# A change to a kernel

A Trainium2 kernel in Tile. Each change is traced through the code before it is run; then its result is given, and at the end why.

## The inputs

From the reference program:

~~~python
D_MODEL = 1024
BATCH = 1
SEQ = 512
DEPTH = 1
N_Q_HEADS = 16
N_KV_HEADS = 4
HEAD_DIM = 64
WINDOW = 128
ATTN_BLOCK = 128
ATTN_Q = N_Q_HEADS * HEAD_DIM
ATTN_KV = N_KV_HEADS * HEAD_DIM
SSM_EXPAND = 2
D_INNER = SSM_EXPAND * D_MODEL
SSM_HEAD_DIM = 64
N_SSM_HEADS = D_INNER // SSM_HEAD_DIM
N_SSM_GROUPS = 4
HEADS_PER_GROUP = N_SSM_HEADS // N_SSM_GROUPS
D_STATE = 128
CONV_WIDTH = 4
CHUNK = 128
CONV_DIM = D_INNER + 2 * N_SSM_GROUPS * D_STATE
OFF_Q = 0
OFF_K = OFF_Q + ATTN_Q
OFF_V = OFF_K + ATTN_KV
OFF_Z = OFF_V + ATTN_KV
OFF_XBC = OFF_Z + D_INNER
OFF_DT = OFF_XBC + CONV_DIM
OFF_GA = OFF_DT + N_SSM_HEADS
OFF_GS = OFF_GA + D_MODEL
D_IN_PROJ = OFF_GS + D_MODEL
D_FF = 2816
FFN_RES_WEIGHT = 0.5
LN_EPS = 1e-5
RMS_EPS = 1e-5
DEEPNORM_ALPHA = (2.0 * DEPTH) ** 0.25
DEEPNORM_BETA = (8.0 * DEPTH) ** -0.25
kernel_name = "hybrid_swa_sink_ssd_macaron_deepnorm"
_first_inputs = setup_inputs
_narrow_inputs = setup_inputs
~~~

The reference program's inputs, by name, type and shape:

~~~text
x: float32 [1, 512, 1024]
ffn1_w_gate: float32 [1, 1024, 2816]
ffn1_w_up: float32 [1, 1024, 2816]
ffn1_w_down: float32 [1, 2816, 1024]
ln1_g: float32 [1, 1024]
ln1_b: float32 [1, 1024]
w_in: float32 [1, 1024, 8736]
conv_w: float32 [1, 4, 3072]
conv_b: float32 [1, 3072]
dt_bias: float32 [1, 32]
a_log: float32 [1, 32]
d_skip: float32 [1, 32]
ssm_norm_w: float32 [1, 2048]
sinks: float32 [1, 16]
w_attn_branch: float32 [1, 1024, 1024]
w_ssm_branch: float32 [1, 2048, 1024]
w_out: float32 [1, 1024, 1024]
ln2_g: float32 [1, 1024]
ln2_b: float32 [1, 1024]
ffn2_w_gate: float32 [1, 1024, 2816]
ffn2_w_up: float32 [1, 1024, 2816]
ffn2_w_down: float32 [1, 2816, 1024]
ln3_g: float32 [1, 1024]
ln3_b: float32 [1, 1024]
~~~

## The kernel

This version passes the check below.

~~~python
import math
from contextlib import ExitStack
import concourse.bass as bass
import concourse.tile as tile
from concourse import mybir
from concourse._compat import with_exitstack
from concourse.masks import make_identity
F32 = mybir.dt.float32
F32R = mybir.dt.float32r
AF = mybir.ActivationFunctionType
ALU = mybir.AluOpType
P = 128
NT = 4
SEQ = 512
DM = 1024
DFF = 2816
NFF = DFF // P
NKV = 4
HD = 64
NG = 4
HPG = 8
NH = 32
OFF_K = 1024
OFF_V = 1280
OFF_Z = 1536
OFF_XBC = 3584
OFF_DT = 6656
OFF_GA = 6688
OFF_GS = 7712
ALPHA = 2.0 ** 0.25
LN_EPS = 1e-5
RMS_EPS = 1e-5
MASKED = -3.0e38
@with_exitstack
def hybrid_layer(
    ctx: ExitStack,
    tc: tile.TileContext,
    x, f1g, f1u, f1d, ln1g, ln1b, w_in, conv_w, conv_b, dt_bias, a_log, d_skip, norm_w, sinks,
    w_attn, w_ssm, w_out, ln2g, ln2b, f2g, f2u, f2d, ln3g, ln3b, out,
):
    nc = tc.nc
    x, out = x[0], out[0]
    f1g, f1u, f1d, f2g, f2u, f2d = (w[0] for w in (f1g, f1u, f1d, f2g, f2u, f2d))
    w_in, w_attn, w_ssm, w_out = (w[0] for w in (w_in, w_attn, w_ssm, w_out))
    keep = ctx.enter_context(tc.tile_pool(name="keep", bufs=1))
    wp = ctx.enter_context(tc.tile_pool(name="wp", bufs=4))
    psum = ctx.enter_context(tc.tile_pool(name="psum", bufs=4, space=bass.MemoryType.PSUM))
    dram = ctx.enter_context(tc.tile_pool(name="dram", bufs=1, space=bass.MemoryType.DRAM))
    def acc(name="acc"):
        return psum.tile([P, 512], F32, tag="acc", name=name)
    def sm(name="sm"):
        return psum.tile([P, 512], F32, tag="sm", name=name)
    def f(ap):
        return ap.bitcast(F32)
    heads = keep.tile([P, 3, NH], F32, name="heads")
    dtB, aB, dB = (heads[:, i] for i in range(3))
    ident = keep.tile([P, P], F32, name="ident")
    make_identity(nc, ident)
    ones = keep.tile([P, P], F32, name="ones")
    nc.vector.memset(ones, 1.0)
    upper = keep.tile([P, P], F32, name="upper")
    nc.gpsimd.affine_select(upper, ones, [[1, P]], ALU.is_ge, 0.0, base=0, channel_multiplier=-1)
    lower = keep.tile([P, P], F32, name="lower")
    nc.gpsimd.affine_select(lower, ones, [[-1, P]], ALU.is_gt, 0.0, base=0, channel_multiplier=1)
    lower_r = keep.tile([P, P], F32R, name="lower_r")
    nc.vector.tensor_copy(lower_r, lower)
    quarter = keep.tile([P, P], F32, name="quarter")
    nc.vector.tensor_scalar_mul(quarter, upper, 0.25)
    band = keep.tile([P, 2, P], F32, name="band")
    nc.vector.memset(band, 0.0)
    nc.gpsimd.affine_select(band[:, 0], band[:, 0], [[1, P]], ALU.is_gt, MASKED, base=0, channel_multiplier=-1)
    nc.gpsimd.affine_select(band[:, 1], band[:, 1], [[-1, P]], ALU.is_ge, MASKED, base=0, channel_multiplier=1)
    cols = keep.tile([P, 128], F32, name="cols")
    mhalf = cols[:, 120:124]
    nc.vector.memset(mhalf, -0.5)
    xT = keep.tile([P, 8, 2, SEQ], F32R, name="xT")
    x1d = dram.tile([SEQ, DM], F32, name="x1d")
    x2d = dram.tile([SEQ, DM], F32, name="x2d")
    m1d = dram.tile([8, P, SEQ], F32, name="m1d")
    gad = dram.tile([8, P, SEQ], F32, name="gad")
    gsd = dram.tile([8, P, SEQ], F32, name="gsd")
    def split_w(raw, n, shape, pool=None, own=0):
        h = (pool or wp).tile([P, 1024], F32R, tag="wh", name="wh", bufs=own or 4)
        l = (pool or wp).tile([P, 1024], F32R, tag="wl", name="wl", bufs=own or 4)
        nc.scalar.copy(h[:, :n], raw[:, :n])
        nc.vector.tensor_tensor(l[:, :n], raw[:, :n], f(h[:, :n]), ALU.subtract)
        a = shape[0]
        return (h[:, :n].rearrange("p (a b) -> p a b", a=a), l[:, :n].rearrange("p (a b) -> p a b", a=a))
    def fetch_w(*srcs):
        raw = wp.tile([P, 1024], F32, tag="raw", name="raw", bufs=3)
        a = srcs[0].shape[1]
        b = sum(s.shape[2] for s in srcs)
        rv = raw[:, :a * b].rearrange("p (a b) -> p a b", a=a)
        at = 0
        for s in srcs:
            nc.sync.dma_start(rv[:, :, at:at + s.shape[2]], s)
            at += s.shape[2]
        return raw, a * b, (a, b)
    def load_w(*srcs, pool=None, own=0):
        return split_w(*fetch_w(*srcs), pool=pool, own=own)
    def wcols(w, r0, nk, c0, n):
        return w[r0:r0 + nk * P, c0:c0 + n].rearrange("(k p) c -> p k c", p=P)
    cur = {}
    def mm3(ps, lh, ll, rh, rl, start, stop):
        nc.tensor.matmul(ps, lh, rh, start=start, stop=False)
        nc.tensor.matmul(ps, lh, rl, start=False, stop=False)
        cur["mm"] = nc.tensor.matmul(ps, ll, rh, start=False, stop=stop)
    def gemm_T(w, act, kk, col=0, ps=None, tok=slice(0, SEQ)):
        ps = ps or acc()
        wh, wl = w
        n = len(kk)
        for i, k in enumerate(kk):
            mm3(ps[:, tok], wh[:, i, col:col + P], wl[:, i, col:col + P], act[:, k, 0, tok], act[:, k, 1, tok], i == 0, i == n - 1)
        return ps
    def row_bcast(pool, vec, n, name):
        t = pool.tile([P, n], F32, name=name)
        nc.gpsimd.dma_start(t, vec.partition_broadcast(P))
        return t
    def split_act(dst, ps):
        a = nc.scalar.copy(dst[0], ps)
        b = nc.vector.tensor_tensor(dst[1], ps, f(dst[0]), ALU.subtract)
        return a.ins, b.ins
    def to_xT(t, b, r):
        ps = sm()
        for j in range(4):
            nc.tensor.transpose(ps[:, j * P:(j + 1) * P], r[:, j * P:(j + 1) * P], ident)
        d = xT[:, 4 * b:4 * b + 4]
        split_act((d[:, :, 0, t * P:(t + 1) * P], d[:, :, 1, t * P:(t + 1) * P]), ps.rearrange("p (j t) -> p j t", j=4))
    def norm_scale(sts, t, st, eps):
        mv = sts[:, 64 + 16 * t:80 + 16 * t]
        nc.vector.bn_aggr(mv[:, 0:2], st)
        nc.vector.tensor_scalar_add(mv[:, 2:3], mv[:, 1:2], eps)
        nc.gpsimd.tensor_tensor(mv[:, 3:4], mv[:, 2:3], mhalf[:, 0:1], ALU.pow)
        return mv[:, 0:1], mv[:, 3:4]
    def down(act, w, n_k, tail, own, scale, res, pool, gB, bB, eps, then):
        pss = [[None] * NT, [None] * NT]
        n2 = n_k // 2
        def mms(half, kk, w2, t):
            for j in range(2):
                k = 2 * kk + j
                tok = slice(t * P, (t + 1) * P)
                ps = pss[half][t]
                mm3(ps, act[:, k, 0, tok], act[:, k, 1, tok], w2[0][:, j], w2[1][:, j], k == 0, k == n_k - 1)
        tw = pool
        rs = []
        sts = pool.tile([P, P], F32, name="sts")
        for t in range(NT):
            r = pool.tile([P, DM], F32, name="r", bufs=4)
            nc.gpsimd.dma_start(r, res[t * P:(t + 1) * P, :])
            rs.append((r, sts[:, 16 * t:16 * t + 12].rearrange("p (a b) -> p a b", a=2)))
        def residual(half, t):
            r, st = rs[t]
            hs = slice(half * 512, half * 512 + 512)
            nc.vector.scalar_tensor_tensor(r[:, hs], pss[half][t], scale, r[:, hs], ALU.mult, ALU.add)
            nc.vector.bn_stats(st[:, half], r[:, hs])
        for half in range(2):
            pss[half] = [(sm if half == 0 else acc)(f"dn{half}{t}") for t in range(NT)]
            n_tail = tail if half == 1 else 0
            for kk in range(n2 - n_tail):
                w2 = load_w(wcols(w, kk * 256, 2, half * 512, 512))
                for t in range(NT):
                    mms(half, kk, w2, t)
            if half == 0:
                for t in range(NT):
                    residual(0, t)
        ws = [load_w(wcols(w, kk * 256, 2, 512, 512), pool=tw if i < own else None, own=own if i < own else 0)
              for i, kk in enumerate(range(n2 - tail, n2))]
        for t in range(NT):
            for i, w2 in enumerate(ws):
                mms(1, n2 - tail + i, w2, t)
            residual(1, t)
            r, st = rs[t]
            mu, rstd = norm_scale(sts, t, st, eps)
            for half in range(2):
                hs = slice(half * 512, half * 512 + 512)
                nc.vector.scalar_tensor_tensor(r[:, hs], r[:, hs], mu, gB[:, hs], ALU.subtract, ALU.mult)
                nc.vector.scalar_tensor_tensor(r[:, hs], r[:, hs], rstd, bB[:, hs], ALU.mult, ALU.add)
                then(t, half, r[:, hs])
    def ffn(wg, wu, wd, g, b, res, then, early=0, first=(), aside=None):
        with tc.tile_pool(name="ffn", bufs=1) as pool:
            gB = row_bcast(pool, g[0], DM, "gB")
            bB = row_bcast(pool, b[0], DM, "bB")
            hT = pool.tile([P, NFF, 2, SEQ], F32R, name="hT")
            pairs = {}
            def gate_up(i, toks):
                if i not in pairs:
                    ws = first if first and i == 0 else [load_w(wcols(w, 0, 8, i * P, P)) for w in (wg, wu)]
                    pairs[i] = [(w2, acc()) for w2 in ws]
                for w2, ps in pairs[i]:
                    gemm_T(w2, xT, range(8), ps=ps, tok=toks)
            for i in range(NFF):
                if early and i == 0:
                    for j in range(1):
                        gate_up(j, slice(0, early * P))
                gate_up(i, slice(early * P, SEQ) if early and i < 1 else slice(0, SEQ))
                pg, pu = (ps for _, ps in pairs.pop(i))
                t = pool.tile([P, SEQ], F32, tag="t", name="t", bufs=3)
                ins = nc.scalar.activation(t, pg, AF.Tanh, scale=0.5).ins
                if aside and i == 4:
                    aside(pool, ins)
                nc.vector.scalar_tensor_tensor(t, t, 1.0, pg, ALU.add, ALU.mult)
                nc.vector.tensor_tensor(t, t, pu, ALU.mult)
                split_act((hT[:, i, 0], hT[:, i, 1]), t)
            down(hT, wd, NFF, 4, 1, 0.25 / ALPHA, res, pool, gB, bB, LN_EPS / ALPHA ** 2, then)
    nc.scalar.activation(mhalf[:, 1:2], mhalf[:, 0:1], AF.Tanh)
    with tc.tile_pool(name="start", bufs=1) as pool:
        raw = fetch_w(wcols(f1g, 0, 8, 0, P))
        rs = []
        for k in range(8):
            rs.append(pool.tile([P, NT, P], F32, name="r0", bufs=8))
            nc.sync.dma_start(rs[k], x[:, k * P:(k + 1) * P].rearrange("(t p) c -> p t c", p=P))
        raw2 = fetch_w(wcols(f1u, 0, 8, 0, P))
        first = [split_w(*raw)]
        for k in range(8):
            ps = sm()
            for t in range(NT):
                nc.tensor.transpose(ps[:, t * P:(t + 1) * P], rs[k][:, t], ident)
            a, b = split_act((xT[:, k, 0], xT[:, k, 1]), ps)
        with tc.issue_after(a), tc.issue_after(b):
            first.append(split_w(*raw2))
    def small_operands(pool, ins):
        rows = pool.tile([P, 2, P], F32, tag="t", name="rows", bufs=3)
        nc.gpsimd.dma_start(rows[:96, 0], conv_w[0].rearrange("w (t p) -> (w t) p", p=P))
        nc.gpsimd.dma_start(rows[:24, 1], conv_b[0].rearrange("(t p) -> t p", p=P))
        for t, v in ((dtB, dt_bias), (aB, a_log), (dB, d_skip)):
            nc.gpsimd.dma_start(t, v[0].partition_broadcast(P))
        ps = sm()
        nc.tensor.transpose(ps[:, :96], rows[:96, 0], ident[:96, :96])
        nc.tensor.transpose(ps[:, 96:120], rows[:24, 1], ident[:24, :24])
        with tc.issue_after(ins):
            nc.scalar.copy(cols[:, :120], ps[:, :120])
            nc.scalar.activation(aB, aB, AF.Exp)
            nc.scalar.mul(aB, aB, -2.0)
            nc.scalar.mul(dB, dB, 0.5)
    def after(d):
        def then(t, half, r):
            nc.sync.dma_start(d[t * P:(t + 1) * P, half * 512:half * 512 + 512], r)
            to_xT(t, half, r)
        return then
    ffn(f1g, f1u, f1d, ln1g, ln1b, x, after(x1d), first=first, aside=small_operands)
    with tc.tile_pool(name="mix", bufs=1) as mix:
        dtv = mix.tile([P, NT, NH], F32, name="dtv")
        cst = {}
        def conv_tile(tl, pool):
            w = load_w(wcols(w_in, 0, 8, OFF_XBC + tl * P, P))
            ps = gemm_T(w, xT, range(8))
            if tl < 16:
                ct = mix.tile([P, SEQ], F32, name="ct", bufs=3)
            else:
                ct = pool.tile([P, SEQ], F32, name="BT" if tl < 20 else "CT")
            nc.scalar.activation(ct, ps, AF.Identity, bias=cols[:, 96 + tl:97 + tl], scale=cols[:, 72 + tl:73 + tl])
            for d in (1, 2, 3):
                i = (3 - d) * 24 + tl
                nc.vector.scalar_tensor_tensor(ct[:, d:], ps[:, :SEQ - d], cols[:, i:i + 1], ct[:, d:], ALU.mult, ALU.add)
            th = mix.tile([P, SEQ], F32, name="th", bufs=2)
            nc.scalar.activation(th, ct, AF.Tanh, scale=0.5)
            nc.vector.scalar_tensor_tensor(ct, th, 1.0, ct, ALU.add, ALU.mult)
            if tl < 16:
                g, i = tl // 4, tl % 4
                if i == 0:
                    cst["x", g] = pool.tile([P, NT, 512], F32, name="xn")
                dst = cst["x", g][:, :, i * P:(i + 1) * P]
            elif tl < 20:
                cst["B", tl - 16] = ct
                cst["Bn", tl - 16] = pool.tile([P, NT, P], F32, name="Bn")
                dst = cst["Bn", tl - 16]
            else:
                cst["C", tl - 20] = ct
                return
            def turn():
                ps = sm()
                for c in range(NT):
                    nc.tensor.transpose(ps[:, c * P:(c + 1) * P], ct[:, c * P:(c + 1) * P], ident)
                nc.scalar.copy(dst, ps.rearrange("p (c n) -> p c n", c=NT))
            return turn
        def z_tiles(g, pool):
            pss = []
            def part(k2):
                if k2 == 0:
                    pss.extend(acc("z") for _ in range(NT))
                w2 = load_w(wcols(w_in, k2 * 256, 2, OFF_Z + g * 512, 512))
                for t in range(NT):
                    tok = slice(t * P, (t + 1) * P)
                    for j in range(2):
                        k = 2 * k2 + j
                        mm3(pss[t], xT[:, k, 0, tok], xT[:, k, 1, tok], w2[0][:, j], w2[1][:, j], k == 0, k == 7)
                if k2 < 3:
                    return
                for t in range(NT):
                    zs = pool.tile([P, 512], F32, name="zs", bufs=4)
                    nc.scalar.activation(zs, pss[t], AF.Tanh, scale=0.5)
                    nc.vector.scalar_tensor_tensor(zs, zs, 1.0, pss[t], ALU.add, ALU.mult)
                    cst["z", g, t] = zs
            return [lambda k2=k2: part(k2) for k2 in range(4)]
        def xbc(g, pool):
            order = [4 * g + i for i in range(4)] + [16 + g, 20 + g]
            return [lambda tl=tl: conv_tile(tl, pool) for tl in order]
        def weave(mains, side=(), steps=0, first=0, free=0):
            side, done, late = iter(side), 0, []
            for i, m in enumerate(mains):
                nxt = m()
                with tc.issue_after(cur["mm"].ins):
                    if len(late) == 2:
                        fn = late.pop(0)
                        if fn:
                            fn()
                    late.append(nxt)
                    while done < steps * (i + 1 - first) // (len(mains) - first - free) and done < steps:
                        next(side, None)
                        done += 1
            for fn in late:
                if fn:
                    fn()
            for _ in side:
                pass
        with tc.tile_pool(name="attn", bufs=1) as ap:
            vs = ap.tile([P, NT, 2, 256], F32R, name="vs")
            kparts = [(0, 3), (3, 3), (6, 2)]
            wv = [load_w(wcols(w_in, k0 * P, n, OFF_V, 256), wcols(w_in, k0 * P, n, OFF_DT, NH)) for k0, n in kparts]
            for t in range(NT):
                ps = acc("vdt")
                tok = slice(t * P, (t + 1) * P)
                for (k0, n), w2 in zip(kparts, wv):
                    for j in range(n):
                        k = k0 + j
                        mm3(ps[:, :288], xT[:, k, 0, tok], xT[:, k, 1, tok], w2[0][:, j], w2[1][:, j], k == 0, k == 7)
                split_act((vs[:, t, 0], vs[:, t, 1]), ps[:, :256])
                nc.vector.tensor_tensor(dtv[:, t], ps[:, 256:288], dtB, ALU.add)
            dth = mix.tile([P, NT, NH], F32, name="dth")
            dA = mix.tile([P, NT, NH], F32, name="dA")
            dAr = mix.tile([P, 2, NT, NH], F32R, name="dAr")
            dec = mix.tile([P, 3, NT, NH], F32, name="dec")
            tmp = ap.tile([P, 4, NT, NH], F32, tag="ta", name="tmp", bufs=2)
            e, s, s2, q = (tmp[:, i] for i in range(4))
            nc.vector.scalar_tensor_tensor(e, dtv, -1.0, dtv, ALU.mult, ALU.max)
            nc.scalar.activation(e, e, AF.Exp, scale=-1.0)
            nc.vector.tensor_scalar_add(s, e, 2.0)
            nc.vector.reciprocal(s, s)
            nc.vector.tensor_tensor(s, s, e, ALU.mult)
            nc.vector.tensor_tensor(s2, s, s, ALU.mult)
            nc.vector.tensor_scalar_mul(q, s2, 1.0 / 17.0)
            for d in (15, 13, 11, 9, 7, 5, 3):
                nc.vector.scalar_tensor_tensor(q, q, 1.0 / d, s2, ALU.add, ALU.mult)
            nc.vector.scalar_tensor_tensor(q, q, 1.0, s, ALU.add, ALU.mult)
            nc.vector.tensor_scalar(dth, dtv, 0.0, 0.5, ALU.max, ALU.mult)
            nc.vector.tensor_tensor(dth, dth, q, ALU.add)
            nc.vector.tensor_tensor(dA, dth, aB.unsqueeze(1).broadcast_to([P, NT, NH]), ALU.mult)
            nc.vector.tensor_copy(dAr[:, 0], dA)
            nc.vector.tensor_tensor(dAr[:, 1], dA, f(dAr[:, 0]), ALU.subtract)
            ps = sm()
            dAf = dA.rearrange("p c h -> p (c h)")
            for i, m in enumerate((upper, lower, ones)):
                nc.tensor.matmul(ps[:, i * P:(i + 1) * P], m, dAf, start=True, stop=True)
            decf = dec.rearrange("p a c h -> p (a c h)")
            nc.scalar.activation(decf, ps[:, :384], AF.Exp)
            nc.vector.tensor_scalar_mul(decf[:, :256], decf[:, :256], 0.5)
            kT = ap.tile([P, NKV, 2, SEQ], F32R, name="kT")
            aT = ap.tile([P, 8, 2, SEQ], F32R, name="aT")
            qTs = {}
            def k_tile(i):
                ps = gemm_T(load_w(wcols(w_in, 0, 8, OFF_K + i * P, P)), xT, range(8))
                for j in range(2):
                    s_, o_ = slice(j * 64, j * 64 + 64), slice(64 - j * 64, 128 - j * 64)
                    g = 2 * i + j
                    nc.scalar.copy(kT[s_, g, 0], ps[s_])
                    nc.vector.tensor_tensor(kT[s_, g, 1], ps[s_], f(kT[s_, g, 0]), ALU.subtract)
                    nc.scalar.copy(kT[o_, g, 0], ps[s_])
                    nc.vector.tensor_copy(kT[o_, g, 1], f(kT[s_, g, 1]))
            def q_tile(i):
                g = i // 2
                if i % 2 == 0:
                    qTs[g] = ap.tile([P, 2, 2, SEQ], F32R, name="qT", bufs=2)
                ps = gemm_T(load_w(wcols(w_in, 0, 8, i * P, P)), xT, range(8))
                split_act((qTs[g][:, i % 2, 0], qTs[g][:, i % 2, 1]), ps)
            def attention():
                units = [(g, t) for g in range(NKV) for t in range(NT)]
                st = {}
                smls = ap.tile([P, 4, 8, 4], F32, name="smls")
                sinkB = smls[:, 3].rearrange("p a b -> p (a b)")[:, :16]
                nc.gpsimd.dma_start(sinkB, sinks[0].partition_broadcast(P))
                def scores(u):
                    g, t = u
                    tok = slice(t * P, (t + 1) * P)
                    nk = 1 if t == 0 else 2
                    ks = slice((t + 1 - nk) * P, (t + 1) * P)
                    pr = ap.tile([P, 4, 2 * P], F32, name="pr", bufs=2)
                    s3 = 4 * g + t
                    sml = smls[:, s3 % 3]
                    mx, nm, rs, es, rc = (sml[:, i] for i in range(5))
                    sink = sinkB[:, 4 * g:4 * g + 4]
                    bandv = band.rearrange("p a b -> p (a b)")[:, (2 - nk) * P:]
                    pss = [sm().rearrange("p (a b) -> p a b", a=2) for _ in range(2)]
                    for i in range(2):
                        for hh in range(2):
                            pp = slice(hh * 64, hh * 64 + 64)
                            q_, k_ = qTs[g][pp, i, :, tok], kT[pp, g, :, ks]
                            mm3(pss[hh][:, i, :nk * P], q_[:, 0], q_[:, 1], k_[:, 0], k_[:, 1], True, True)
                    for h in range(4):
                        nc.vector.tensor_tensor_reduce(
                            out=pr[:, h, :nk * P], in0=pss[h % 2][:, h // 2, :nk * P], in1=bandv, op0=ALU.add, op1=ALU.max,
                            scale=1.0, scalar=MASKED, accum_out=mx[:, h:h + 1])
                    nc.vector.scalar_tensor_tensor(nm, mx, 0.125, sink, ALU.mult, ALU.max)
                    nc.vector.tensor_tensor(es, sink, nm, ALU.subtract)
                    nc.vector.tensor_scalar_mul(nm, nm, -1.0)
                    for h in range(4):
                        nc.scalar.activation(pr[:, h, :nk * P], pr[:, h, :nk * P], AF.Exp, bias=nm[:, h:h + 1],
                                             scale=0.125, accum_out=rs[:, h:h + 1])
                    nc.scalar.activation(es, es, AF.Exp)
                    nc.vector.tensor_tensor(rc, rs, es, ALU.add)
                    nc.vector.reciprocal(rc, rc)
                    for h in range(4):
                        nc.vector.tensor_scalar_mul(pr[:, h, :nk * P], pr[:, h, :nk * P], rc[:, h:h + 1])
                    st[u] = (pr, nk)
                def turn(u):
                    pr, nk = st[u]
                    pts = []
                    for b in range(nk):
                        ps = sm()
                        for h in range(4):
                            nc.tensor.transpose(ps[:, h * P:(h + 1) * P], pr[:, h, b * P:(b + 1) * P], ident)
                        pt = ap.tile([P, 2, 4 * P], F32R, name="pt", bufs=3)
                        split_act((pt[:, 0], pt[:, 1]), ps)
                        pts.append(pt)
                    st[u] = pts
                def values(u):
                    g, t = u
                    pts = st.pop(u)
                    ps = sm()
                    nk = len(pts)
                    for b in range(nk):
                        v_ = vs[:, t + 1 - nk + b, :, g * HD:(g + 1) * HD]
                        mm3(ps[:HD], v_[:, 0], v_[:, 1], pts[b][:, 0], pts[b][:, 1], b == 0, b == nk - 1)
                    d = aT[:, 2 * g:2 * g + 2, :, t * P:(t + 1) * P]
                    pv = ps[:HD].rearrange("p (i j q) -> p i j q", i=2, j=2)
                    split_act((d[:HD, :, 0], d[:HD, :, 1]), pv[:, :, 0])
                    odd = ap.tile([HD, 2, P], F32R, name="odd", bufs=2)
                    split_act((odd, d[HD:, :, 1]), pv[:, :, 1])
                    nc.scalar.copy(d[HD:, :, 0], pv[:, :, 1])
                n = len(units)
                for s_ in range(n + 2):
                    if s_ < n:
                        scores(units[s_])
                    if 0 <= s_ - 2 < n:
                        values(units[s_ - 2])
                    if 0 <= s_ - 1 < n:
                        turn(units[s_ - 1])
                    yield
            def gate_tile(j):
                ps = gemm_T(load_w(wcols(w_in, 0, 8, OFF_GA + j * P, P)), xT, range(8))
                ta = ap.tile([P, SEQ], F32, tag="ta", name="ta", bufs=2)
                nc.scalar.activation(ta, ps, AF.Tanh, scale=0.5)
                nc.gpsimd.dma_start(gad[j], ta)
            def y_attn_tile(j):
                ps = gemm_T(load_w(wcols(w_attn, 0, 8, j * P, P)), aT, range(8))
                ta = ap.tile([P, SEQ], F32, tag="ta", name="ta", bufs=2)
                nc.gpsimd.dma_start(ta, gad[j])
                nc.vector.scalar_tensor_tensor(ta, ta, 1.0, ps, ALU.add, ALU.mult)
                nc.gpsimd.dma_start(m1d[j], ta)
            k_tile(0)
            q_tile(0)
            q_tile(1)
            k_tile(1)
            side = attention()
            mains = [lambda i=i: q_tile(i) for i in range(2, 8)] + xbc(0, mix)
            mains += [lambda j=j: gate_tile(j) for j in range(8)]
            weave(mains, side, 18, 0, 2)
            for j in range(8):
                y_attn_tile(j)
        with tc.tile_pool(name="ssd", bufs=1) as sp:
            ysum = sp.tile([P, 8, SEQ], F32, name="ysum")
            def ssd(g):
                uT = sp.tile([P, 4, 2, SEQ], F32R, name="uT", bufs=1)
                cst["u", g] = uT
                xn, BT, CT, Bn = cst["x", g], cst["B", g], cst["C", g], cst["Bn", g]
                hs = slice(g * HPG, (g + 1) * HPG)
                normB = sp.tile([P, 512], F32, name="normB", bufs=1)
                nc.gpsimd.dma_start(normB, norm_w[0, g * 512:(g + 1) * 512].partition_broadcast(P))
                def hb(ap):
                    return ap.unsqueeze(2).broadcast_to([P, HPG, HD])
                def hv(ap):
                    return ap.rearrange("p (h d) -> p h d", h=HPG)
                st = [{} for _ in range(NT)]
                def lead(c):
                    st[c]["ud"] = []
                    for q4 in range(2):
                        ud = sp.tile([P, 2, 4, P], F32R, name="ud", bufs=2)
                        h0 = g * HPG + 4 * q4
                        for i in range(2):
                            nc.gpsimd.tensor_tensor(
                                ud[:, i], upper.unsqueeze(1).broadcast_to([P, 4, P]),
                                f(dAr[:, i, c, h0:h0 + 4]).unsqueeze(2).broadcast_to([P, 4, P]), ALU.mult)
                        st[c]["ud"].append(ud)
                def decays(c):
                    tok = slice(c * P, (c + 1) * P)
                    segs = []
                    for ud in st[c]["ud"]:
                        ps = sm()
                        udv = ud.rearrange("p i h l -> p i (h l)")
                        nc.tensor.matmul(ps, lower_r, udv[:, 0], start=True, stop=False)
                        nc.tensor.matmul(ps, lower_r, udv[:, 1], start=False, stop=True)
                        seg = sp.tile([P, 4, P], F32, name="seg", bufs=4)
                        nc.scalar.activation(seg.rearrange("p h l -> p (h l)"), ps, AF.Exp)
                        segs.append(seg)
                    pcb = sm()
                    nc.tensor.matmul(pcb[:, :P], BT[:, tok], CT[:, tok], start=True, stop=True)
                    cb = sp.tile([P, P], F32, name="cb", bufs=2)
                    nc.vector.tensor_tensor(cb, pcb[:, :P], quarter, ALU.mult)
                    for seg in segs:
                        nc.vector.tensor_tensor(seg, seg, cb.unsqueeze(1).broadcast_to([P, 4, P]), ALU.mult)
                    xdt = sp.tile([P, 512], F32, name="xdt", bufs=2)
                    nc.vector.tensor_tensor(hv(xdt), hv(xn[:, c]), hb(dth[:, c, hs]), ALU.mult)
                    yx = sp.tile([P, 512], F32, name="yx", bufs=2)
                    nc.gpsimd.tensor_tensor(hv(yx), hv(xn[:, c]), hb(dB[:, hs]), ALU.mult)
                    xds = None
                    if c + 1 < NT:
                        xds = sp.tile([P, 512], F32, name="xds", bufs=1)
                        nc.gpsimd.tensor_tensor(hv(xds), hv(xdt), hb(dec[:, 1, c, hs]), ALU.mult)
                    st[c].update(segs=segs, xdt=xdt, yx=yx, xds=xds)
                def products(c):
                    tok = slice(c * P, (c + 1) * P)
                    segs, xdt, yx, xds = (st[c][k] for k in ("segs", "xdt", "yx", "xds"))
                    py = sm()
                    for h in range(HPG):
                        nc.tensor.matmul(py[:, h * HD:(h + 1) * HD], segs[h // 4][:, h % 4], xdt[:, h * HD:(h + 1) * HD],
                                         start=True, stop=True)
                    nc.vector.tensor_tensor(yx, yx, py, ALU.add)
                    if c > 0:
                        prev = st[c]["prev"]
                        po = sm()
                        nc.tensor.matmul(po, CT[:, tok], prev, start=True, stop=True)
                        yo = sp.tile([P, 512], F32, name="yo", bufs=1)
                        nc.vector.tensor_tensor(hv(yo), hv(po), hb(dec[:, 0, c, hs]), ALU.mult)
                        nc.vector.tensor_tensor(yx, yx, yo, ALU.add)
                    if c + 1 < NT:
                        pst = sm()
                        nc.tensor.matmul(pst, Bn[:, c], xds, start=True, stop=True)
                        new = sp.tile([P, 512], F32, name="prev", bufs=2)
                        if c == 0:
                            nc.vector.tensor_copy(new, pst)
                        else:
                            nc.gpsimd.tensor_tensor(hv(new), hv(prev), hb(dec[:, 2, c, hs]), ALU.mult)
                            nc.vector.tensor_tensor(new, new, pst, ALU.add)
                        st[c + 1]["prev"] = new
                    nc.vector.tensor_tensor(yx, yx, cst.pop(("z", g, c)), ALU.mult)
                    rs = sp.tile([P, P], F32, name="rs", bufs=2)
                    sq = sp.tile([P, 512], F32, name="yo", bufs=1)
                    nc.scalar.activation(sq, yx, AF.Square, accum_out=rs[:, 0:1])
                    nc.vector.tensor_scalar(rs[:, 0:1], rs[:, 0:1], 1.0 / 512.0, 4.0 * RMS_EPS, ALU.mult, ALU.add)
                    nc.gpsimd.tensor_tensor(rs[:, 1:2], rs[:, 0:1], mhalf[:, 0:1], ALU.pow)
                    nc.vector.scalar_tensor_tensor(yx, yx, rs[:, 1:2], normB, ALU.mult, ALU.mult)
                def turn(c):
                    tok = slice(c * P, (c + 1) * P)
                    yx = st[c]["yx"]
                    ps = sm()
                    for i in range(4):
                        nc.tensor.transpose(ps[:, i * P:(i + 1) * P], yx[:, i * P:(i + 1) * P], ident)
                    split_act((uT[:, :, 0, tok], uT[:, :, 1, tok]), ps.rearrange("p (i t) -> p i t", i=4))
                lead(0)
                yield
                for c in range(NT + 1):
                    if c < NT:
                        decays(c)
                        yield
                    if c > 0:
                        turn(c - 1)
                    if c < NT:
                        products(c)
                        if c + 1 < NT:
                            lead(c + 1)
                        yield
            def w_ssm_tiles(g, done):
                def two(j2):
                    w = load_w(wcols(w_ssm, g * 512, 4, j2 * 256, 256))
                    for c in range(2):
                        j = 2 * j2 + c
                        done(j, gemm_T(w, cst["u", g], range(4), c * P))
                return [lambda j2=j2: two(j2) for j2 in range(4)]
            def first(j, ps):
                nc.scalar.copy(ysum[:, j], ps)
            def add(j, ps):
                nc.vector.tensor_tensor(ysum[:, j], ysum[:, j], ps, ALU.add)
            def gs_tile(j):
                ps = gemm_T(load_w(wcols(w_in, 0, 8, OFF_GS + j * P, P)), xT, range(8))
                tg = sp.tile([P, SEQ], F32, name="tg", bufs=1)
                nc.scalar.activation(tg, ps, AF.Tanh, scale=0.5)
                nc.gpsimd.dma_start(gsd[j], tg)
                m1 = sp.tile([P, SEQ], F32, name="m1", bufs=1)
                nc.gpsimd.dma_start(m1, m1d[j])
                nc.vector.scalar_tensor_tensor(ysum[:, j], tg, 1.0, ysum[:, j], ALU.add, ALU.mult)
                nc.vector.tensor_tensor(ysum[:, j], ysum[:, j], m1, ALU.add)
            def last(j, ps):
                t = sp.tile([P, SEQ], F32, name="zs", bufs=4)
                nc.gpsimd.dma_start(t, gsd[j])
                nc.vector.scalar_tensor_tensor(t, t, 1.0, ps, ALU.add, ALU.mult)
                nc.vector.tensor_tensor(t, t, ysum[:, j], ALU.add)
                split_act((xT[:, j, 0], xT[:, j, 1]), t)
            weave(z_tiles(0, sp) + xbc(1, sp) + z_tiles(1, sp), ssd(0), 10, 2, 4)
            weave(w_ssm_tiles(0, first) + xbc(2, mix) + z_tiles(2, sp), ssd(1), 10, 0, 2)
            weave(w_ssm_tiles(1, add) + xbc(3, sp) + z_tiles(3, sp), ssd(2), 10, 0, 2)
            weave(w_ssm_tiles(2, add) + [lambda j=j: gs_tile(j) for j in range(8)], ssd(3), 10, 0, 2)
            for m in w_ssm_tiles(3, last):
                m()
        with tc.tile_pool(name="proj", bufs=1) as pool:
            gB = row_bcast(pool, ln2g[0], DM, "gB2")
            bB = row_bcast(pool, ln2b[0], DM, "bB2")
            down(xT, w_out, 8, 4, 3, 0.5 / ALPHA, x1d, pool, gB, bB, LN_EPS / ALPHA ** 2, after(x2d))
    ffn(f2g, f2u, f2d, ln3g, ln3b, x2d,
        lambda t, half, r: nc.sync.dma_start(out[t * P:(t + 1) * P, half * 512:half * 512 + 512], r), NT - 1)
_INS = ["x", "ffn1_w_gate", "ffn1_w_up", "ffn1_w_down", "ln1_g", "ln1_b", "w_in", "conv_w", "conv_b", "dt_bias", "a_log",
        "d_skip", "ssm_norm_w", "sinks", "w_attn_branch", "w_ssm_branch", "w_out", "ln2_g", "ln2_b", "ffn2_w_gate",
        "ffn2_w_up", "ffn2_w_down", "ln3_g", "ln3_b"]
_OUTS = [((1, 512, 1024), "float32")]
def kernel(**inputs):
    import numpy as _np
    import concourse.bacc as _bacc
    import concourse.tile as _tile
    from concourse import mybir as _mybir
    from concourse.bass_utils import run_bass_kernel_spmd as _run
    nc = _bacc.Bacc("TRN2", target_bir_lowering=False, num_devices=1)
    arrays, args = {}, []
    for name in _INS:
        a = _np.ascontiguousarray(inputs[name])
        arrays[f"in_{name}_dram"] = a
        args.append(nc.dram_tensor(f"in_{name}_dram", a.shape, _mybir.dt.from_np(a.dtype), kind="ExternalInput").ap())
    for i, (shape, dtype) in enumerate(_OUTS):
        dt = _mybir.dt.from_np(_np.dtype(dtype))
        args.append(nc.dram_tensor(f"out_{i}_dram", shape, dt, kind="ExternalOutput").ap())
    with _tile.TileContext(nc) as tc:
        hybrid_layer(tc, *args)
    r = _run(nc, [arrays], core_ids=[0])
    return r.results[0]["out_0_dram"]
~~~

## The check

Each version is built for the chip and then run in the instruction-level simulator with its race detector on. The run must end, and the outputs must be finite and agree with the reference within bounds. A version can fail by a data race, a semaphore race, a deadlock, NaN or inf, wrong values, a read of memory that it has not written, or a refusal by the build. The simulator fills memory that was never written with NaN and refuses most reads of bytes that still belong to an earlier tile. Tile gives a tile its slot at its first write; tiles of one tag take their slots in the order in which the code first writes them, while other ready work may be reordered; a deadlock over slots is found when the kernel is built. The race detector takes semaphore waits and drains, with what follows from them, as order. Queue order serves between TensorE's matmuls and transposes, except in the row-tile case below; on another engine it does not order a compute instruction's write after an earlier compute instruction's read, whatever the distance. It also counts as data races, when nothing orders them, two engines on one PSUM bank and 32-partition quadrant, reads included; two matmuls from different row tiles of one tiling mode into one bank and quadrant; and two Pool instructions in which different Q7 cores both read or both write the same 16 partitions, the cores being counted from each operand's start partition. A wait on an engine's compute instruction covers its earlier compute instructions. Most reads of SBUF or PSUM bytes last written under another tensor's name are refused, padding included.

## Change 1, to the kernel above

~~~diff
--- before.py
+++ after.py
@@ -349,11 +349,17 @@
             nc.vector.tensor_tensor(dAr[:, 1], dA, f(dAr[:, 0]), ALU.subtract)
             ps = sm()
             dAf = dA.rearrange("p c h -> p (c h)")
+            rows = ap.tile([P, SEQ], F32, tag="ta", name="ta", bufs=2)
+            nc.gpsimd.dma_start(rows[:16, :P], norm_w[0].rearrange("(t p) -> t p", p=P))
+            nc.tensor.transpose(ps[:, 3 * P:3 * P + 16], rows[:16, :P], ident[:16, :16])
+            nwc = heads[:, 0]
+            nc.scalar.copy(nwc[:, :16], ps[:, 3 * P:3 * P + 16])
             for i, m in enumerate((upper, lower, ones)):
                 nc.tensor.matmul(ps[:, i * P:(i + 1) * P], m, dAf, start=True, stop=True)
             decf = dec.rearrange("p a c h -> p (a c h)")
             nc.scalar.activation(decf, ps[:, :384], AF.Exp)
-            nc.vector.tensor_scalar_mul(decf[:, :256], decf[:, :256], 0.5)
+            nc.vector.tensor_scalar_mul(dec[:, 0], dec[:, 0], 0.5)
+            nc.vector.scalar_tensor_tensor(dec[:, 1], dec[:, 1], 0.5, dth, ALU.mult, ALU.mult)
             kT = ap.tile([P, NKV, 2, SEQ], F32R, name="kT")
             aT = ap.tile([P, 8, 2, SEQ], F32R, name="aT")
             qTs = {}
@@ -473,8 +479,6 @@
                 cst["u", g] = uT
                 xn, BT, CT, Bn = cst["x", g], cst["B", g], cst["C", g], cst["Bn", g]
                 hs = slice(g * HPG, (g + 1) * HPG)
-                normB = sp.tile([P, 512], F32, name="normB", bufs=1)
-                nc.gpsimd.dma_start(normB, norm_w[0, g * 512:(g + 1) * 512].partition_broadcast(P))
                 def hb(ap):
                     return ap.unsqueeze(2).broadcast_to([P, HPG, HD])
                 def hv(ap):
@@ -505,23 +509,22 @@
                     nc.tensor.matmul(pcb[:, :P], BT[:, tok], CT[:, tok], start=True, stop=True)
                     cb = sp.tile([P, P], F32, name="cb", bufs=2)
                     nc.vector.tensor_tensor(cb, pcb[:, :P], quarter, ALU.mult)
-                    for seg in segs:
-                        nc.vector.tensor_tensor(seg, seg, cb.unsqueeze(1).broadcast_to([P, 4, P]), ALU.mult)
-                    xdt = sp.tile([P, 512], F32, name="xdt", bufs=2)
-                    nc.vector.tensor_tensor(hv(xdt), hv(xn[:, c]), hb(dth[:, c, hs]), ALU.mult)
+                    for h in range(HPG):
+                        s_, h_ = segs[h // 4][:, h % 4], g * HPG + h
+                        nc.vector.scalar_tensor_tensor(s_, s_, dth[:, c, h_:h_ + 1], cb, ALU.mult, ALU.mult)
                     yx = sp.tile([P, 512], F32, name="yx", bufs=2)
                     nc.gpsimd.tensor_tensor(hv(yx), hv(xn[:, c]), hb(dB[:, hs]), ALU.mult)
                     xds = None
                     if c + 1 < NT:
                         xds = sp.tile([P, 512], F32, name="xds", bufs=1)
-                        nc.gpsimd.tensor_tensor(hv(xds), hv(xdt), hb(dec[:, 1, c, hs]), ALU.mult)
-                    st[c].update(segs=segs, xdt=xdt, yx=yx, xds=xds)
+                        nc.gpsimd.tensor_tensor(hv(xds), hv(xn[:, c]), hb(dec[:, 1, c, hs]), ALU.mult)
+                    st[c].update(segs=segs, yx=yx, xds=xds)
                 def products(c):
                     tok = slice(c * P, (c + 1) * P)
-                    segs, xdt, yx, xds = (st[c][k] for k in ("segs", "xdt", "yx", "xds"))
+                    segs, yx, xds = (st[c][k] for k in ("segs", "yx", "xds"))
                     py = sm()
                     for h in range(HPG):
-                        nc.tensor.matmul(py[:, h * HD:(h + 1) * HD], segs[h // 4][:, h % 4], xdt[:, h * HD:(h + 1) * HD],
+                        nc.tensor.matmul(py[:, h * HD:(h + 1) * HD], segs[h // 4][:, h % 4], xn[:, c, h * HD:(h + 1) * HD],
                                          start=True, stop=True)
                     nc.vector.tensor_tensor(yx, yx, py, ALU.add)
                     if c > 0:
@@ -547,14 +550,17 @@
                     nc.scalar.activation(sq, yx, AF.Square, accum_out=rs[:, 0:1])
                     nc.vector.tensor_scalar(rs[:, 0:1], rs[:, 0:1], 1.0 / 512.0, 4.0 * RMS_EPS, ALU.mult, ALU.add)
                     nc.gpsimd.tensor_tensor(rs[:, 1:2], rs[:, 0:1], mhalf[:, 0:1], ALU.pow)
-                    nc.vector.scalar_tensor_tensor(yx, yx, rs[:, 1:2], normB, ALU.mult, ALU.mult)
+                    nc.scalar.activation(yx, yx, AF.Copy, scale=rs[:, 1:2])
                 def turn(c):
                     tok = slice(c * P, (c + 1) * P)
                     yx = st[c]["yx"]
                     ps = sm()
                     for i in range(4):
                         nc.tensor.transpose(ps[:, i * P:(i + 1) * P], yx[:, i * P:(i + 1) * P], ident)
-                    split_act((uT[:, :, 0, tok], uT[:, :, 1, tok]), ps.rearrange("p (i t) -> p i t", i=4))
+                    for i in range(4):
+                        w_, p_ = nwc[:, 4 * g + i:4 * g + i + 1], ps[:, i * P:(i + 1) * P]
+                        nc.scalar.activation(uT[:, i, 0, tok], p_, AF.Copy, scale=w_)
+                        nc.vector.scalar_tensor_tensor(uT[:, i, 1, tok], p_, w_, f(uT[:, i, 0, tok]), ALU.mult, ALU.subtract)
                 lead(0)
                 yield
                 for c in range(NT + 1):
~~~

### Trace

1. The diff, hunk by hunk.
- Hunk 1: adds `rows` (pool `ap`, tag `ta`, bufs=2), a GpSimd DMA of `norm_w` into `rows[:16, :P]`, a transpose into `ps[:, 384:400]` of the `sm` tile that also takes the three decay matmuls, and a ScalarE copy into `nwc = heads[:, 0]`, the bytes of `dtB`. The scaling of `decf[:, :256]` is split: `dec[:, 0]` times 0.5, `dec[:, 1]` times 0.5 times `dth`.
- Hunk 2: removes `normB` and its DMA.
- Hunk 3: each `seg` head slice is multiplied by the scalar `dth[:, c, h_]` and by `cb`. `xdt` is removed, and `xds` and the `py` matmuls read `xn`.
- Hunk 4: `yx` is scaled by `rs[:, 1:2]` on ScalarE. `turn` replaces `split_act` with four pairs of ScalarE and VectorE instructions that read `ps` and apply `nwc`.

2. Slots of tag `ta`. First writes in code order: `tmp`, `rows`, eight `ta` in `gate_tile`, eight in `y_attn_tile`. `tmp` is [P, 4, 4, 32], 2048 bytes a partition, and `rows` is [P, 512] fp32, also 2048, so the tag does not grow. `tmp` takes one slot and `rows` the other. `tmp` is free after `dth += q`, and `rows` after its transpose. Does either release wait on a gate tile? The transpose needs the DMA and an `sm` slot, whose earlier holders come from the first `ffn` and are read without any gate tile. No cycle forms.

3. The `norm_w` load. `norm_w[0]` has D_INNER = 2048 elements, which `(t p) -> t p` with p=128 makes [16, 128], matching `rows[:16, :P]`. Both sides are fp32, so nothing is cast. The transpose reads exactly `rows[:16, :P]` and gives [128, 16] at columns 384 to 399, with K=16 against `ident[:16, :16]`. The copy reads those 16 columns. Then `nwc[p, t] = norm_w[t*128 + p]`.

4. The shared bank. One `sm` tile is one bank: 512 fp32, 2 KiB. Issue order is transpose (384:400), ScalarE read (384:400), matmuls at 0, 128 and 256, then Exp on `ps[:, :384]`. Can the ScalarE read overlap a matmul write in the same bank? Tile serialises any same-bank pair of two engines within one tile, so the transpose precedes the copy and the copy precedes the first matmul, each by a semaphore.
Are the transpose and the matmuls from different row tiles? The transpose reads from partition 0, as do the K=128 matmuls, and the chain through the ScalarE copy orders them by waits in any case. The Trainium skill, PSUM — Partial Sum Buffer, states that a first matmul clears the bank's written-bits and not its data. Each of the three matmuls has `start=True, stop=True` on its own columns, so nothing accumulates onto 384:400.

5. Overwriting `dtB`. `heads[:, 0]` is read by `nc.vector.tensor_tensor(dtv[:, t], ps[:, 256:288], dtB, ALU.add)` for t = 0..3, all written before the new copy in the code. The copy is a ScalarE write after VectorE reads in the tile `heads`, which Tile tracks with a cross-engine wait. Is `dtB` read afterwards? Its other uses are the definition and the DMA in `small_operands`, both earlier. The tensor name stays `heads`, so the later reads of `nwc` are reads under the writer's name. The largest index is 4·3+3 = 15, inside the 16 columns written. `aB` and `dB` lie at `heads[:, 1]` and `heads[:, 2]` and are untouched.

6. `dec`. Its shape is [P, 3, 4, 32], and `decf[:, :256]` was `dec[:, 0]` and `dec[:, 1]`, so both keep their 0.5. `dec[:, 1]` and `dth` are both [P, 4, 32] in SBUF from partition 0. Does the partition axis agree? `dec[:, 1]` is exp of `lower`ᵀ·`dAf`, indexed by the source token of the chunk, and `dth[:, c, h]` is indexed by the same token. Old `xds = (xn·dth)·dec1`, new `xds = xn·(dec1·dth)`: equal up to rounding. `dec[:, 1]` has one reader, `xds`, so no factor is applied twice. `dth` is complete at `dth += q`, above the hunk.

7. `seg` and `py`. Is the partition of `seg` the contraction index? In `matmul(py[...], segs[h // 4][:, h % 4], xn[...])` the stationary operand's partition is contracted with the partition of `xn[:, c]`, the source token s. Old: the sum over s of seg·cb·(xn·dth). New: (seg·dth[s])·cb, then times xn. With g=0, h=0, `h_`=0; with g=1, h=5, `segs[1][:, 1]` and `h_`=13, where `lead` has h0 = 8+4 = 12 and head 12+1 = 13; with g=3, h=7, `h_`=31, the last column. The scalar is an fp32 [P, 1] slice in SBUF. `xn` is F32 as `xdt` was, and `xn[:, c, h*64:(h+1)*64]` is a contiguous [128, 64].

8. Lifetime of `xn`. TensorE now reads it in `products(c)`, one yield later than `decays(c)`. `xn` has bufs=1 in each pool: groups 0 and 2 in `mix`, groups 1 and 3 in `sp`. Does the next first write wait on work queued behind it? The `xn` of group 2 is first written in the second `weave` of the `ssd` pool, while the first has issued all of `ssd(0)` by its end. Group 3 is written in the third `weave`, after `ssd(1)` is exhausted. The release is reachable each time, as it is for `CT`, which `products` reads at the same point. Removing `xdt` and `normB` frees 4096 + 2048 bytes a partition and drops only their own waits.

9. Scaling `yx`. The Trainium skill, ScalarE: Activation LUTs, gives scale as an immediate or a [128, 1] pointer, and lists copy in every table set. `rs[:, 1:2]` is fp32 SBUF written by the GpSimd `pow`, a tracked dependency. The ScalarE neighbour before it is the Square that reads `yx`; the in-place write waits on `pow`, which waits on the VectorE step, which waits on Square's `accum_out`.

10. `turn`. After transposing, `ps[p, i*128 + tok]` is channel g·512 + i·128 + p, and `nwc[p, 4g+i] = norm_w[(4g+i)·128 + p]` is the same channel: g=0, i=0 gives 0..127, and g=3, i=3 gives 1920..2047. ScalarE and VectorE alternate on one bank eight times, all within the tile `ps`, so Tile serialises them; VectorE i also waits for the high half written by ScalarE i. The VectorE instruction has one PSUM tensor input, an SBUF scalar and an SBUF second input, all from partition 0. The low half is p·w − hi in fp32, so hi + lo holds the product. All four i and four c cover `uT`.

11. Weighing. Slots, indices, names and arithmetic all close. The riskiest new access is the ScalarE copy from `ps[:, 384:400]` into `heads[:, 0]`, beside three matmuls in one bank and after the reads of `dtB`. It is closed by its source being the single tile of `ps = sm()` and its target the tracked tile `heads`. The remaining risk is a builder check on Copy with a pointer scale and an F32R output, about which the Trainium skill does not say. The version is expected to pass.

Verdict before the run: it passes the check (chance of passing: 80 in 100).

### Result

The version passed the check.

## Why change 1 passed

A near version failed with a data race:

~~~text
PsumBankConflict: PSUM bank conflict (core 0): PE WRITE(sm_526) and the earlier PE WRITE(sm_526) both use PSUM bank 0, partitions 0-31, and nothing orders them: the earlier instruction is PE instruction #274 and engine PE is only synchronized with PE instructions through #176. PSUM collision: two Tensor Engine matmuls from different row tiles (stationary operands at SBUF partitions 0 and 32, tiling mode 32x128) write the same PSUM bank quadrant (partitions 0-127 and 0-127) without ordering. The PE array runs different row tiles of one tiling mode concurrently; on trn2 this is NRT error 1004 (PSUM_COLLISION) at 4 or more fp32 columns per matmul and silently wrong sums at 1-2 columns.
[cut]
~~~

From that version to this one:

~~~diff
--- before.py
+++ after.py
@@ -53,6 +53,6 @@
     def f(ap):
         return ap.bitcast(F32)
-    heads = keep.tile([P, 4, NH], F32, name="heads")
-    dtB, aB, dB, nwc = (heads[:, i] for i in range(4))
+    heads = keep.tile([P, 3, NH], F32, name="heads")
+    dtB, aB, dB = (heads[:, i] for i in range(3))
     ident = keep.tile([P, P], F32, name="ident")
     make_identity(nc, ident)
@@ -223,5 +223,4 @@
         nc.gpsimd.dma_start(rows[:96, 0], conv_w[0].rearrange("w (t p) -> (w t) p", p=P))
         nc.gpsimd.dma_start(rows[:24, 1], conv_b[0].rearrange("(t p) -> t p", p=P))
-        nc.gpsimd.dma_start(rows[32:48, 1], norm_w[0].rearrange("(t p) -> t p", p=P))
         for t, v in ((dtB, dt_bias), (aB, a_log), (dB, d_skip)):
             nc.gpsimd.dma_start(t, v[0].partition_broadcast(P))
@@ -229,8 +228,6 @@
         nc.tensor.transpose(ps[:, :96], rows[:96, 0], ident[:96, :96])
         nc.tensor.transpose(ps[:, 96:120], rows[:24, 1], ident[:24, :24])
-        nc.tensor.transpose(ps[:, 128:144], rows[32:48, 1], ident[32:48, 32:48])
         with tc.issue_after(ins):
             nc.scalar.copy(cols[:, :120], ps[:, :120])
-            nc.scalar.copy(nwc[:, :16], ps[:, 128:144])
             nc.scalar.activation(aB, aB, AF.Exp)
             nc.scalar.mul(aB, aB, -2.0)
@@ -353,4 +350,9 @@
             ps = sm()
             dAf = dA.rearrange("p c h -> p (c h)")
+            rows = ap.tile([P, SEQ], F32, tag="ta", name="ta", bufs=2)
+            nc.gpsimd.dma_start(rows[:16, :P], norm_w[0].rearrange("(t p) -> t p", p=P))
+            nc.tensor.transpose(ps[:, 3 * P:3 * P + 16], rows[:16, :P], ident[:16, :16])
+            nwc = heads[:, 0]
+            nc.scalar.copy(nwc[:, :16], ps[:, 3 * P:3 * P + 16])
             for i, m in enumerate((upper, lower, ones)):
                 nc.tensor.matmul(ps[:, i * P:(i + 1) * P], m, dAf, start=True, stop=True)
~~~

The most fragile addition is the transpose that turns `norm_w` into per-partition columns. The Trainium skill, PSUM — Partial Sum Buffer, states that different row tiles cannot write one bank at the same time, and the message states the same rule; queue order on TensorE does not cover that case.

The near version loaded `norm_w` into `rows[32:48, 1]` and issued `nc.tensor.transpose(ps[:, 128:144], rows[32:48, 1], ident[32:48, 32:48])` directly after `nc.tensor.transpose(ps[:, 96:120], rows[:24, 1], ident[:24, :24])`. Both write the one `sm` tile, one bank, with no other engine's access between them. The message names stationary operands at partitions 0 and 32 in tiling mode 32x128, which is this pair: 24 rows from partition 0 and 16 rows from partition 32. No other TensorE operand of that version starts at partition 32. The output has 16 columns, above the 4 at which the message gives error 1004.

The passing version loads into `rows[:16, :P]` and transposes with `ident[:16, :16]`, so the operand starts at partition 0. The other writers of that `ps` are three matmuls with 128-row operands from partition 0, and `nc.scalar.copy(nwc[:, :16], ps[:, 3 * P:3 * P + 16])` stands between, which Tile orders with waits. The two older transposes in `small_operands` remain and are safe because both start at partition 0. A chip run of either version: not run.

The trace in hindsight. Step 4 decided it: it asked whether the transpose and the matmuls come from different row tiles, found every operand starting at partition 0, and added the ordering through the ScalarE copy. That is the hazard on which the near version failed. The doubt left in step 11, a builder check on Copy with a pointer scale and an F32R output, is settled for the build and the simulator; on a chip it is not run. The slot releases of steps 2 and 8 are confirmed by the build finding no deadlock.

To carry over. When a transpose or matmul with few rows is added to a PSUM tile that other TensorE instructions write, compare the start partitions of their SBUF operands. Different row tiles of one tiling mode in one bank and quadrant need a wait or an explicit drain between them, or separate PSUM tiles.
